# A change to a kernel

A Trainium2 kernel in raw Bass. Each change is traced through the code before it is run; then its result is given, and at the end why.

## The inputs

From the reference program:

~~~python
D_MODEL = 1024
BATCH = 1
SEQ = 512
DEPTH = 1
MIX_WIDTH = D_MODEL
DIFF_WIDTH = MIX_WIDTH // 2
RET_WIDTH = MIX_WIDTH - DIFF_WIDTH
N_DIFF_HEADS = 4
DIFF_V_DIM = DIFF_WIDTH // N_DIFF_HEADS
DIFF_QK_DIM = DIFF_V_DIM // 2
N_RET_HEADS = 4
RET_V_DIM = RET_WIDTH // N_RET_HEADS
RET_QK_DIM = RET_V_DIM // 2
DIFF_QK_COLS = N_DIFF_HEADS * 2 * DIFF_QK_DIM
RET_QK_COLS = N_RET_HEADS * RET_QK_DIM
SPLIT_SIZES = (DIFF_QK_COLS, DIFF_QK_COLS, DIFF_WIDTH, RET_QK_COLS, RET_QK_COLS, RET_WIDTH, RET_WIDTH)
SPLIT_POINTS = (512, 1024, 1536, 1792, 2048, 2560)
IN_COLS = 3072
ROPE_THETA = 500000.0
ROPE_FRACTION = 4
RET_THETA = 10000.0
Q_BLOCK = 128
RET_CHUNK = 128
N_KEYS = 128
N_EXPERTS = N_KEYS * N_KEYS
PEER_HEADS = 8
PEER_TOPK = 16
PEER_KEY_DIM = 256
PEER_TOKEN_BLOCK = 128
EPS = 1e-6
RWKV_HEAD = 64
D_RWKV = D_MODEL // 2
N_RWKV_HEADS = D_RWKV // RWKV_HEAD
DECAY_LORA = 64
AAA_LORA = 64
GATE_LORA = 160
LN_X_EPS = 64e-5
D_CONV = D_MODEL // 2
CONV_WIDTH = 3
def setup_inputs(seed=0):
    out = dict(first_inputs(seed))
    for name, value in second_inputs(seed + 1).items():
        if name != "x":
            out[name + "_2"] = value
    return out
def setup_inputs(seed=0):
    import zlib
    import numpy as np
    out = dict(_drawn_inputs(seed))
    spreads = {}
    factors = {'diff_lambda': 3.791,
     'ret_norm_g': 2.721,
     'b_gate_2': 8.0,
     'w_lora_w_2': 8.0,
     'a0_2': 5.353,
     'k_k_2': 3.568,
     'k_a_2': 3.192,
     'ln_x_w_2': 4.117,
     'ln_x_b_2': 8.0,
     'norm_xattn_2': 8.0,
     'norm_mem_2': 7.927,
     'norm_mlp_2': 6.406}
    for name, (base, spread) in spreads.items():
        noise = np.random.default_rng([zlib.crc32(name.encode()), seed]).standard_normal(out[name].shape)
        drawn = base * np.exp(spread * noise) if base else spread * noise
        out[name] = __import__('jax').numpy.asarray(drawn.astype(out[name].dtype))
    for name, factor in factors.items():
        out[name] = (out[name] * factor).astype(out[name].dtype)
    return out
~~~

## The kernel

This version passes the check below. Parts that the changes do not touch are left out, as marked.

~~~python
import math
import concourse.bass as bass
from concourse import mybir
from contextlib import ExitStack
F32 = mybir.dt.float32
F32R = mybir.dt.float32r
U32 = mybir.dt.uint32
ALU = mybir.AluOpType
ACT = mybir.ActivationFunctionType
AX = mybir.AxisListType
P = 128
T = 512
# ... lines 13 to 29 left out
PICKS = PEER_HEADS * TOPK
# ... lines 31 to 37 left out
GT = 64
# ... lines 39 to 46 left out
        self.sem = ctx.enter_context(nc.semaphore(name))
# ... lines 48 to 54 left out
        self.orders = orders
# ... lines 56 to 79 left out
    def load(self, sp, k, slot, dram, index, free=True):
# ... lines 81 to 121 left out
    def multiply(self, pe, loop, k, per, out, acts, first=True, last=True, chunks=range(C), tokens=T, before_chunk=None):
# ... lines 123 to 134 left out
def build_program(nc, aps, out_t, stop=99):
# ... lines 136 to 139 left out
    rwkv = {k[5:]: v for k, v in aps.items() if k.startswith("rwkv_")}
# ... lines 141 to 143 left out
    with ctx:
# ... lines 145 to 148 left out
        def sb(name, shape, dt=F32, c=None):
            name = fresh(name)
            return (c or ctx).enter_context(nc.sbuf_tensor(name, shape, dt))
# ... lines 152 to 159 left out
        psum = ctx.enter_context(nc.psum_tensor("psum", [P, 8, T], F32))
# ... lines 161 to 293 left out
        def linear(n, acts, evacuate, engine, tokens=T, prologue=False, norm=None, parts=None, more=(), before=None, then=None, along=None):
# ... lines 295 to 300 left out
            def bank(k):
# ... lines 302 to 407 left out
        def scaled(dst, tokens=T):
# ... lines 409 to 545 left out
        with ExitStack() as local, nc.Block() as block:
# ... lines 547 to 663 left out
            def _(dve):
# ... lines 665 to 697 left out
                nc.vector.tensor_reduce(small[:, 2:4], lam_v[:, 0::2, :], AX.X, ALU.add).then_inc(lam_step.sem, 1)
# ... lines 699 to 701 left out
                nc.vector.tensor_scalar(neg_lam, neg_lam, -LAMBDA_INIT, None, ALU.add).then_inc(lam_step.sem, 1)
# ... lines 703 to 707 left out
                for it in range(steps):
# ... lines 709 to 717 left out
                    nc.vector.scalar_tensor_tensor(amap[:, it % 2, :], probs[:, it % 2, 1, :], stats[:, it, 7:8], probs[:, it % 2, 0, :],
                                                   ALU.mult, ALU.add).then_inc(combined.sem, 1)
# ... lines 720 to 728 left out
        with ExitStack() as local, nc.Block() as block:
# ... lines 730 to 778 left out
            def _(act):
                for j in range(HEADS):
                    act.wait_ge(v_turned.sem, TURNS + j + 1)
                    nc.scalar.activation(v_tok[:, j, :], psum[:, 4 + j, :], ACT.Copy).then_inc(v_copied.sem, 1)
# ... lines 783 to 797 left out
                for j in range(HEADS):
                    act.wait_ge(gn_out.sem, gn_out.at(j + 1))
                    nc.scalar.activation(mix_hi[:, j, :], diff_out[:, j, :], ACT.Copy, scale=gain_d).then_inc(split_hi_ready.sem, 1)
# ... lines 801 to 807 left out
            def _(dve):
                def log_decay(h):
                    nc.vector.tensor_scalar(decay[:, h, :], dist[:, 0, :], lgf[:, h:h + 1], None, ALU.mult).then_inc(arg0_ready.sem, 1)
                    dve.wait_ge(arg0_ready.sem, h + 1)
                    nc.vector.scalar_tensor_tensor(decay[:, h, :], dist[:, 1, :], lgf[:, HEADS + h:HEADS + h + 1], decay[:, h, :],
                                                   ALU.mult, ALU.add).then_inc(arg_ready.sem, 1)
# ... lines 814 to 816 left out
                for j, n in enumerate(ret_rotary):
                    dve.wait_ge(rope_cos.sem, ROPES + j + 1)
                    dve.wait_ge(rope_sin.sem, ROPES + j + 1)
                    nc.vector.tensor_tensor(proj[:, n, :], by_cos[:, j, :], by_sin[:, j, :], ALU.add).then_inc(rope_done.sem, 1)
# ... lines 821 to 870 left out
        class Ups:
# ... lines 872 to 880 left out
            def product(self, pe, k):
                self.free_bank(pe, None, k, None)
                weights.multiply(pe, None, k, None, psum[:, self.bank + k % 2, :], (act_hi, act_lo)).then_inc(weights.unit_done.sem, 1)
            def copy(self, act, loop, k, per):
# ... lines 885 to 887 left out
                nc.scalar.activation(self.buffer[:, k % 2, :], psum[:, self.bank + k % 2, :], ACT.Copy).then_inc(up_copied.sem, 1)
# ... lines 889 to 902 left out
        with peer_local, nc.Block() as block:
# ... lines 904 to 913 left out
            place = sb("best_places", [P, PICKS], U32, local)
# ... lines 915 to 951 left out
            def _(act):
                def copy_scores(tile):
# ... lines 954 to 956 left out
                    nc.scalar.activation(scores_sb[:, tile % 2, :, :], psum[:, 0:4, :].rearrange("p b (l n) -> p (b l) n", n=P),
                                         ACT.Copy).then_inc(list_copied.sem, 1)
# ... lines 959 to 965 left out
                for tile in range(TT):
# ... lines 967 to 973 left out
                    nc.scalar.activation(picks_t[:, :, tile * P:(tile + 1) * P], psum[:, 4, 0:3 * P].rearrange("p (r t) -> p r t", r=3),
                                         ACT.Copy).then_inc(picks_copied.sem, 1)
# ... lines 976 to 988 left out
            def _(dve):
                dve.wait_ge(keys_loaded.sem, 32)
                for tile in range(TT):
# ... lines 992 to 1009 left out
                    nc.vector.tensor_tensor(pairs, top_s[:, 0::2, :].unsqueeze(3).to_broadcast([P, PEER_HEADS, TOPK, TOPK]),
                                            top_s[:, 1::2, :].unsqueeze(2).to_broadcast([P, PEER_HEADS, TOPK, TOPK]), ALU.add).then_inc(top.sem, 1)
# ... lines 1012 to 1017 left out
                    for h in range(PEER_HEADS):
                        nc.vector.max_index(place[:, h * TOPK:h * TOPK + 8], best[:, h, 0:8], cand[:, h, :]).then_inc(top.sem, 1)
# ... lines 1020 to 1022 left out
                    for h in range(PEER_HEADS):
                        dve.wait_ge(top.sem, n1 + 1 + 3 * PEER_HEADS + h + 1)
                        nc.vector.max_index(place[:, h * TOPK + 8:(h + 1) * TOPK], best[:, h, 8:16], cand_rest[:, h, :]).then_inc(top.sem, 1)
# ... lines 1026 to 1029 left out
                    nc.vector.tensor_tensor(gates, best[:, :, :], best[:, :, 0:1].to_broadcast([P, PEER_HEADS, TOPK]), ALU.subtract).then_inc(choose.sem, 1)
                    dve.wait_ge(top.sem, n0 + TOP_STEPS)
                    nc.vector.tensor_scalar(place_a[:], place[:], 4, None, ALU.logical_shift_right).then_inc(choose.sem, 1)
                    nc.vector.tensor_scalar(place_b[:], place[:], TOPK - 1, None, ALU.bitwise_and).then_inc(choose.sem, 1)
# ... lines 1034 to 1038 left out
                    for side, one_hots in ((1, first_j), (0, choose)):
                        nc.vector.tensor_tensor(hot[:, side, :, :], iota[:, 0:TOPK].unsqueeze(1).to_broadcast([P, PICKS, TOPK]),
                                                places[:, side, :].unsqueeze(2).to_broadcast([P, PICKS, TOPK]), ALU.is_equal).then_inc(one_hots.sem, 1)
# ... lines 1042 to 1044 left out
                    nc.vector.tensor_reduce(picks[:, 0, :], hot[:, 0, :, :], AX.X, ALU.add).then_inc(choose.sem, 1)
                    dve.wait_ge(second.sem, tile + 1)
                    nc.vector.tensor_reduce(picks[:, 1, :], hot[:, 1, :, :], AX.X, ALU.add).then_inc(choose.sem, 1)
                    dve.wait_ge(gate_exp.sem, tile + 1)
                    nc.vector.tensor_reduce(gate_sum[:, 0, :], gates, AX.X, ALU.add).then_inc(choose.sem, 1)
# ... lines 1050 to 1052 left out
                    nc.vector.tensor_tensor(gates, gates, gate_sum[:, 1, :].unsqueeze(2).to_broadcast([P, PEER_HEADS, TOPK]), ALU.mult).then_inc(choose.sem, 1)
# ... lines 1054 to 1065 left out
        GSTEPS = GT // QUAD
# ... lines 1067 to 1071 left out
        with ExitStack() as local, nc.Block() as block:
# ... lines 1073 to 1134 left out
            def _(act):
                act.sem_inc(gates_stored[0].sem, 16)
                act.sem_inc(gates_stored[1].sem, 16)
                with act.Fori(0, T // LOOP_TOKENS) as i:
                    for u in range(LOOP_UNITS):
                        half = u * C // GSTEPS
                        if u * C % GSTEPS == 0:
                            act.wait_ge(gates_stored[half].sem, i * 16 + 16)
                        weights.hi_step(act, i, u + weights.AHEAD, LOOP_UNITS)
                        for c in range(C):
                            n = u * C + c
                            act.wait_ge(dense_ready.sem, i * LOOP_STEPS + (n + HOTS + 1))
                            nc.scalar.activation(stage[:, half, :, n % GSTEPS * QUAD:(n % GSTEPS + 1) * QUAD],
                                                 psum[:, c % 2, :].rearrange("p (t j) -> p j t", t=QUAD), ACT.Copy).then_inc(dense_copied.sem, 1)
# ... lines 1149 to 1153 left out
            def _(sp):
                load_ups(sp, 0)
                dram, index = weights.source(weights.u0)
                with sp.Fori(0, T // LOOP_TOKENS) as i:
                    for u in range(LOOP_UNITS):
                        weights.load(sp, i * LOOP_UNITS + (u + RING), (weights.u0 + u) % RING, dram, i * LOOP_UNITS + (index + u + RING))
                        ups.store(sp, i, u, LOOP_UNITS)
                        if (u + 1) * C % GSTEPS == 0:
                            half = u * C // GSTEPS
                            sp.wait_ge(dense_copied.sem, i * LOOP_STEPS + ((u + 1) * C + 2))
                            sp.dma_start(gates_dram[i * 2 + half], stage[:, half, :, :].rearrange("p j t -> p (j t)")).then_inc(gates_stored[half].sem, 16)
# ... lines 1165 to 1167 left out
                for half in range(2):
                    sp.wait_ge(gates_stored[half].sem, 16 * (GBLOCKS // 2 + 1))
# ... lines 1170 to 1178 left out
        def feed_forward(groups, acts, function, gates, h_hi, h_lo, raw_act, raw_gated, gate_tile=None, first_group=0):
# ... lines 1180 to 1184 left out
            with nc.Block() as block:
# ... lines 1186 to 1202 left out
                def _(pe):
                    if first:
                        pe.sem_inc(read.sem, RING)
                    with pe.Fori(0, groups) as i:
# ... lines 1207 to 1209 left out
                        for d in range(C):
                            pe.wait_ge(out_free.sem, i * C + (base + d + 1))
                            bank = psum[:, 4 + d % RING, :]
# ... lines 1213 to 1220 left out
                def _(act):
                    def body(i, last):
                        for k in range(per):
# ... lines 1224 to 1227 left out
                            if k < C:
# ... lines 1229 to 1231 left out
                                nc.scalar.activation(h_hi[:, k, :], raw_gated[:, k % 2, :], ACT.Copy).then_inc(ffn_hi.sem, 1)
# ... lines 1233 to 1243 left out
                def _(dve):
                    def body(i, last):
                        for k in range(per):
# ... lines 1247 to 1254 left out
                            if k < C:
# ... lines 1256 to 1259 left out
                                one = raw_act[:, k % 2, :]
                                out = raw_gated[:, k % 2, :]
                                if gates:
                                    one, out = (a.rearrange("p (b t) -> p b t", t=GT) for a in (one, out))
                                nc.vector.tensor_tensor(out, one, other, ALU.mult).then_inc(gated.sem, 1)
# ... lines 1265 to 1269 left out
                            else:
                                d = k - C
                                dve.wait_ge(w.unit_done.sem, i * per + w.done(k))
                                nc.vector.tensor_tensor(x[:, d, :], x[:, d, :], psum[:, 4 + d % RING, :], ALU.add).then_inc(out_free.sem, 1)
# ... lines 1274 to 1285 left out
        def stored_groups(local):
# ... lines 1287 to 1290 left out
            with nc.Block() as block:
# ... lines 1292 to 1336 left out
                def _(act):
# ... lines 1338 to 1340 left out
                    def inner(i, c):
# ... lines 1342 to 1346 left out
                        nc.scalar.activation(inner_hi[:, c, :], group[:, c, :], ACT.Copy).then_inc(ffn_hi.sem, 1)
# ... lines 1348 to 1367 left out
                def _(dve):
# ... lines 1369 to 1378 left out
                    def add(i, d):
                        dve.wait_ge(w.unit_done.sem, w.done(last_group[d]) if i is None else i * C + w.done(first + d))
                        nc.vector.tensor_tensor(x[:, d, :], x[:, d, :], psum[:, 4 + d % RING, :], ALU.add).then_inc(out_free.sem, 1)
# ... lines 1382 to 1441 left out
        def load_rwkv(sp):
            for dst, src in ((vecs[:, 0:40], rwkv["vectors"]), (block_ones[:], rwkv["block_ones"]), (block_avg[:], rwkv["block_average"]),
                             (lora[:, 0, :], rwkv["lora_wa"]), (lora[:, 1, :], rwkv["lora_g"][0:P, :]),
                             (lora[0:32, 2, :], rwkv["lora_g"][P:P + 32, :]), (w0_row[:, :], rwkv["w0"]), (sum_masks[:, :, :], rwkv["sum_masks"])):
                sp.dma_start(dst, src).then_inc(rwkv_loaded.sem, 16)
# ... lines 1447 to 1450 left out
        with ExitStack() as local:
# ... lines 1452 to 1461 left out
            def shift(n):
                nc.vector.wait_ge(shift_diff.sem, n + 2)
                nc.vector.scalar_tensor_tensor(R(n), diff[:, n % 2, :], mu[:, n:n + 1], R(n), ALU.mult, ALU.add).then_inc(shifted.sem, 1)
# ... lines 1465 to 1489 left out
        with ExitStack() as local, nc.Block() as block:
# ... lines 1491 to 1505 left out
            def _(pe):
# ... lines 1507 to 1514 left out
                def lora_products(first):
                    for tile in range(first, first + 2):
                        tokens, j = slice(1 + tile * P, 1 + (tile + 1) * P), tile
# ... lines 1518 to 1532 left out
                def decay_sums(j):
                    for pair in range(2):
# ... lines 1535 to 1538 left out
                            pe.wait_ge(scalar_read.sem, count(scalar_reads, "sums", n - 4))
                        for half in range(2):
                            tile = 2 * pair + half
                            mm = nc.tensor.matmul(psum[:, n % 4, half * 2 * P:(half + 1) * 2 * P], decay_in[:, tile, j * P:(j + 1) * P],
# ... lines 1543 to 1573 left out
            def _(act):
# ... lines 1575 to 1590 left out
                def decays(j):
                    for pair in range(2):
# ... lines 1593 to 1597 left out
                        span = slice(2 * pair * P, 2 * (pair + 1) * P)
                        def two(buf):
                            return buf[:, j % 2, span].rearrange("p (h t) -> p h t", h=2)
                        nc.scalar.activation(two(till), sums[:, :, 0, :], ACT.Exp, scale=-KAPPA)
                        nc.scalar.activation(two(back), sums[:, :, 0, :], ACT.Exp, scale=KAPPA)
                        nc.scalar.activation(two(before), sums[:, :, 1, :], ACT.Exp, scale=-KAPPA)
# ... lines 1604 to 1630 left out
            def _(dve):
# ... lines 1632 to 1636 left out
                def k_steps(first):
# ... lines 1638 to 1641 left out
                    for j in pair:
                        dve.wait_ge(vector_step.sem, count(vector_steps, "factor", j))
                        nc.vector.scalar_tensor_tensor(R(K_ + j), factor[:, j % 2, :], 1.0, R(K_ + j), ALU.add, ALU.mult).then_inc(vector_step.sem, 1)
# ... lines 1645 to 1659 left out
                    dve.wait_ge(scalar_read.sem, count(scalar_reads, "sums", 2 * j + 1))
# ... lines 1661 to 1672 left out
                def convolve(j):
# ... lines 1674 to 1676 left out
                    for behind, tap in ((1, 1), (2, 0)):
                        dve.wait_ge(conv_acc.sem, 3 * j + behind)
                        nc.vector.scalar_tensor_tensor(conv_out[:, j, behind:T], u[:, 0:T - behind], taps[:, j, tap:tap + 1], conv_out[:, j, behind:T],
                                                       ALU.mult, ALU.add).then_inc(conv_acc.sem, 1)
# ... lines 1681 to 1733 left out
        LEVELS = 6
        HALVES = 2 * LEVELS
        pair_mm, pair_done = sig("pair_products_ready"), sig("pair_products_masked")
        inverse_first, inverse_t_first = sig("first_inverse_ready"), sig("first_inverse_t_ready")
        part_ready, times_l, prod_copied = sig("joining_blocks_ready"), sig("l_times_inverse_ready"), sig("l_times_inverse_copied")
        joined, inverse_stepped, stepped = sig("joined_blocks_ready"), sig("inverse_stepped"), sig("inverse_t_stepped")
        unit_added = sig("inverse_t_first_step")
        x0_mm, x0_copied, sa_mm, sa_copied = sig("x0_ready"), sig("x0_copied"), sig("sa_ready"), sig("sa_copied")
        y_mm, y_copied, state_mm, state_done, state_step = sig("y_ready"), sig("y_copied"), sig("state_product_ready"), sig("state_updated"), sig("state_step")
        chunk_masks_loaded = sig("chunk_masks_loaded")
        INVERSE, LOWER, LAK, LRB, LRK = range(5)
        pair_order = [(0, n) for n in range(5)]
        for c in range(TT):
            if c + 1 < TT:
                pair_order += [(c + 1, INVERSE), (c + 1, LOWER)]
            if c:
                pair_order += [(c, LAK), (c, LRB), (c, LRK)]
# ... lines 1751 to 1760 stand in the diff
            x0 = sb("chunk_x0", [P, 8, 64], F32, local)
            sa = sb("chunk_sa", [P, 8, 64], F32, local)
            def at_head(h):
                return (h % 2) * 4 + h // 2
            def rows(h):
                return slice(64 * (h % 2), 64 * (h % 2) + 64)
            def both(b):
                return psum[:, b:b + 2, :].rearrange("p b (h t) -> p (b h) t", t=P)
            def half(buf, g):
# ... lines 1770 to 1789 stand in the diff
                    mm.then_inc(pair_mm.sem, 1)
                def turn_vk(c, b):
                    for n, get in enumerate((lambda j: R(V_ + j), lambda j: R(K_ + j))):
                        for j in range(4):
                            mm = nc.tensor.transpose(psum[:, b + n, j * P:(j + 1) * P], get(j)[:, c * P:(c + 1) * P], ident[:])
                    mm.then_inc(tok_turned.sem, 1)
                def turn_b(c, b):
                    for j in range(4):
                        mm = nc.tensor.transpose(psum[:, b, j * P:(j + 1) * P], bb[:, j, c * P:(c + 1) * P], ident[:])
                    mm.then_inc(tok_turned.sem, 1)
# ... lines 1800 to 1814 stand in the diff
                    for g in range(2):
                        n = c * HALVES + 2 * l + g
                        pe.wait_ge(prod_copied.sem, n + 1)
                        if n >= 2:
                            pe.wait_ge(stepped.sem, n - 1)
# ... lines 1820 to 1831 stand in the diff
                        return psum[:, h % 2, (h // 2) * 64:(h // 2 + 1) * 64]
                    if c:
                        for h in range(8):
                            nc.tensor.matmul(out(h), a_(h, c), state[rows(h), h // 2, :], start=h < 2, stop=False)
                    for h in range(8):
                        mm = nc.tensor.matmul(out(h), lak[:, at_head(h), :], v_t[:, h * 64:(h + 1) * 64], start=not c and h < 2, stop=h >= 6)
# ... lines 1838 to 1844 stand in the diff
                    def out(h):
                        return psum[rows(h), h % 2, (h // 2) * P:(h // 2 + 1) * P]
                    if c:
                        for h in range(8):
                            nc.tensor.matmul(out(h), state[rows(h), h // 2, :], r_(h, c), start=h < 2, stop=False)
                    for h in range(8):
                        nc.tensor.matmul(out(h), sa[:, at_head(h), :], lrb[:, at_head(h), :], start=not c and h < 2, stop=False)
                    for h in range(8):
                        mm = nc.tensor.matmul(out(h), v_t[:, h * 64:(h + 1) * 64], lrk[:, at_head(h), :], start=False, stop=h >= 6)
                    mm.then_inc(y_mm.sem, 1)
                def state_products(c):
                    for h in range(8):
                        out = psum[rows(h), 2 + h % 2, (h // 2) * 64:(h // 2 + 1) * 64]
                        nc.tensor.matmul(out, b_t[:, h * 64:(h + 1) * 64], sa[:, at_head(h), :], start=True, stop=False)
                        mm = nc.tensor.matmul(out, k_t[:, h * 64:(h + 1) * 64], v_t[:, h * 64:(h + 1) * 64], start=False, stop=True)
                    mm.then_inc(state_mm.sem, 1)
                def after(c, s):
                    if c:
                        if s == 0:
                            pe.wait_ge(pair_done.sem, pairs_until(c, LOWER) if c == 1 else pairs_until(c - 1, LRK))
# ... lines 1865 to 1868 left out
                        if s == 1:
                            pe.wait_ge(x0_copied.sem, c)
                            pe.wait_ge(stepped.sem, HALVES * c)
# ... lines 1872 to 1877 left out
                    if c + 1 < TT:
                        if s == 4:
                            if c:
                                pe.wait_ge(y_copied.sem, c)
                            else:
                                pe.wait_ge(pair_done.sem, pairs_until(0, LRK))
                            pair(c + 1, INVERSE)
                        if s == 5:
                            if c:
                                pe.wait_ge(state_step.sem, 2 * c - 1)
                            pair(c + 1, LOWER)
                    if 0 < c < TT:
                        if s == 6:
                            if c + 1 < TT:
                                pe.wait_ge(pair_done.sem, pairs_until(c + 1, INVERSE))
# ... lines 1893 to 1895 left out
                        if s == 7:
                            if c + 1 < TT:
                                pe.wait_ge(pair_done.sem, pairs_until(c + 1, LOWER))
# ... lines 1899 to 1901 left out
                        if s == 8:
                            pe.wait_ge(pair_done.sem, pairs_until(c, LAK))
                            pair(c, LRK)
                        if s == 9:
                            pe.wait_ge(pair_done.sem, pairs_until(c, LRB))
                            turn_vk(c, 2)
                        if s == 10:
                            pe.wait_ge(pair_done.sem, pairs_until(c, LRK))
                            turn_b(c, 0)
                pair(0, INVERSE)
                pair(0, LOWER)
                turn_vk(0, 4)
                turn_b(0, 6)
                for n in (LAK, LRB, LRK):
                    pe.wait_ge(pair_done.sem, n - 1)
                    pair(0, n)
                pe.wait_ge(tok_copied.sem, 2)
                for c in range(TT):
                    for l in range(LEVELS):
# ... lines 1921 to 1927 left out
            def _(act):
                def turned(c):
                    b = 2 if c else 4
                    act.wait_ge(tok_turned.sem, 2 * c + 1)
                    nc.scalar.activation(by_token[:, 0:2, :], psum[:, b:b + 2, :], ACT.Copy).then_inc(tok_copied.sem, 1)
                def turned_b(c):
                    act.wait_ge(tok_turned.sem, 2 * c + 2)
                    nc.scalar.activation(b_t, psum[:, 0 if c else 6, :], ACT.Copy).then_inc(tok_copied.sem, 1)
                def after(c, s):
                    if c:
                        if s == 0:
                            act.wait_ge(x0_mm.sem, c)
                            nc.scalar.activation(x0[:, :, :].rearrange("p (g h) v -> p g (h v)", g=2), psum[:, 0:2, 0:256], ACT.Copy).then_inc(x0_copied.sem, 1)
                        if s == 1:
                            act.wait_ge(sa_mm.sem, c)
                            nc.scalar.activation(sa[:, :, :].rearrange("p h v -> p (h v)"), psum[:, 2, :], ACT.Copy).then_inc(sa_copied.sem, 1)
                        if s == 2:
                            act.wait_ge(y_mm.sem, c)
                            for g in range(2):
                                part_rows = slice(64 * g, 64 * g + 64)
                                copied = nc.scalar.activation(y[part_rows, :, (c - 1) * P:c * P], bank4(g)[part_rows, :, :], ACT.Copy)
                            copied.then_inc(y_copied.sem, 1)
                    if 0 < c < TT:
                        if s == 9:
                            turned(c)
                        if s == 10:
                            turned_b(c)
                turned(0)
                turned_b(0)
                for c in range(TT):
# ... lines 1958 to 1988 stand in the diff
            @block.vector
            def _(dve):
# ... lines 1991 to 2001 stand in the diff
                        part_rows = slice(64 * g, 64 * g + 64)
                        new = psum[part_rows, 2 + g, 0:256].rearrange("p (h v) -> p h v", v=64)
                        if c:
                            step = nc.vector.tensor_tensor(state[part_rows, :, :], state[part_rows, :, :], new, ALU.add)
                        else:
                            step = nc.vector.tensor_copy(state[part_rows, :, :], new)
                    step.then_inc(state_step.sem, 1)
                    dve.wait_ge(state_step.sem, 2 * c + 1)
                    nc.vector.tensor_tensor(state[:, :, :], state[:, :, :], mid_decay[:, 1, :, c].unsqueeze(2).to_broadcast([P, 4, 64]),
                                            ALU.mult).then_inc(state_step.sem, 1)
                    dve.wait_ge(state_step.sem, 2 * c + 2)
                    nc.vector.tensor_tensor(state[:, :, :], state[:, :, :], mid_decay[:, 0, :, c + 1].unsqueeze(2).to_broadcast([P, 4, 64]),
                                            ALU.mult).then_inc(state_done.sem, 1)
                def after(c, s):
                    if s == 3 and c:
                        step_state(c - 1)
                    if c + 1 < TT:
                        if s == 4:
                            masked(c + 1, INVERSE)
                        if s == 5:
                            masked(c + 1, LOWER)
                            unit_diagonal(c + 1)
                    if c:
                        if s == 6:
                            masked(c, LAK)
                        if s == 7:
# ... lines 2028 to 2034 stand in the diff
                for n in (LAK, LRB, LRK):
                    masked(0, n)
                for c in range(TT):
                    for l in range(LEVELS):
                        after(c, 2 * l)
# ... lines 2040 to 2047 stand in the diff
            for j in range(4):
                cols = slice(j * P, (j + 1) * P)
                nc.tensor.matmul(psum[:, 4 + j, :], lora[:, 1, cols], R(G_), start=True, stop=False)
                nc.tensor.matmul(psum[:, 4 + j, :], lora[0:32, 2, cols], rw[0:32, G_ + 1, 1:T + 1], start=False, stop=True).then_inc(gate_product.sem, 1)
        def finish_y(dve):
            for j in range(4):
                dve.wait_ge(gn_out.sem, gn_out.at(j + 1))
                nc.vector.tensor_scalar(y[:, j, :], y[:, j, :], lnw[:, j:j + 1], lnb[:, j:j + 1], ALU.mult, ALU.add).then_inc(out_step.sem, 1)
            for j in range(4):
                dve.wait_ge(out_step.sem, j + 1)
                nc.vector.tensor_tensor(y[:, j, :], y[:, j, :], bonus[:, j, :], ALU.add).then_inc(out_step.sem, 1)
# ... lines 2059 to 2080 left out
        with ExitStack() as local, nc.Block() as block:
# ... lines 2082 to 2116 left out
            def _(act):
                for n, (hi, lo, c, part, gain) in enumerate(operands):
                    nc.scalar.activation(hi[:, c, :], part, ACT.Copy, scale=1.0 if gain is None else gain).then_inc(pre_hi.sem, 1)
                act.wait_ge(gate_bias_loaded.sem, 16)
                act.sem_inc(gate_a.sem, 2)
                with act.Fori(0, C // turn) as i:
                    for q in range(turn):
# ... lines 2124 to 2131 left out
                        nc.scalar.activation(inner_hi[:, bass.ds(i * turn + q, 1), :], merged[:, q % 2, :].unsqueeze(1), ACT.Copy).then_inc(merged_hi_ready.sem, 1)
            @block.vector
            def _(dve):
                for n, (hi, lo, c, part, gain) in enumerate(operands):
                    dve.wait_ge(pre_hi.sem, pre_hi.at(n + 1))
                    if gain is None:
                        nc.vector.tensor_tensor(lo[:, c, :], part, hi[:, c, :].bitcast(F32), ALU.subtract).then_inc(pre_lo.sem, 1)
                    else:
                        nc.vector.scalar_tensor_tensor(lo[:, c, :], part, gain, hi[:, c, :].bitcast(F32),
                                                       ALU.mult, ALU.subtract).then_inc(pre_lo.sem, 1)
                with dve.Fori(0, C // turn) as i:
                    for q in range(turn):
# ... lines 2144 to 2152 left out
                        nc.vector.tensor_tensor(merged[:, q % 2, :], gated_b[:, 0, :], gated_b[:, 1, :], ALU.add).then_inc(merged_f.sem, 1)
                        dve.wait_ge(merged_hi_ready.sem, i * turn + (q + 1))
                        nc.vector.tensor_tensor(inner_lo[:, bass.ds(i * turn + q, 1), :], merged[:, q % 2, :].unsqueeze(1),
# ... lines 2156 to 2159 left out
        def add_to_x(loop, k, bank):
            return nc.vector.tensor_tensor(x[:, at(loop, k), :], x[:, at(loop, k), :], bank, ALU.add)
# ... lines 2162 to 2193 left out
        with ExitStack() as local, nc.Block() as block:
# ... lines 2195 to 2239 left out
            def _(act):
                for n in range(2 * MT):
                    act.wait_ge(v_m_turned.sem, n + 1)
                    nc.scalar.activation(v_m[:, n // 2, (n % 2) * T:(n % 2 + 1) * T], psum[:, 4 + n % 2, :], ACT.Copy).then_inc(v_m_copied.sem, 1)
# ... lines 2244 to 2250 left out
                for it in range(XH * TT):
# ... lines 2252 to 2257 left out
                    nc.scalar.activation(pr_t[:, h % 2, :, tile * P:(tile + 1) * P], psum[:, 3, 0:M].rearrange("p (m t) -> p m t", m=MT),
                                         ACT.Copy).then_inc(x_copied.sem, 1)
                    if tile == TT - 1:
                        for e in range(2):
                            act.wait_ge(x_out.sem, 2 * h + e + 1)
                            nc.scalar.activation(out_f[:, 2 * h + e, :], psum[:, 6 + e, :], ACT.Copy).then_inc(x_out_copied.sem, 1)
# ... lines 2264 to 2299 left out
def constants():
# ... lines 2301 to 2303 left out
    def rope(inv, dim, block):
        half = len(inv)
# ... lines 2306 to 2324 left out
    blocks = np.kron(np.eye(2, dtype=f), np.ones((64, 64), f))
# ... lines 2326 to 2397 left out
def kernel(**inputs):
# ... lines 2399 to 2403 left out
    aps = {k: nc.dram_tensor("in_" + k, v.shape, mybir.dt.from_np(v.dtype), kind="ExternalInput").ap() for k, v in arrays.items()}
# ... lines 2405 to 2409 left out
~~~

## The check

Each version is built for the chip and then run in the instruction-level simulator with its race detector on. The run must end, and the outputs must be finite and agree with the reference within bounds. A version can fail by a data race, a semaphore race, a deadlock, NaN or inf, wrong values, a read of memory that it has not written, or a refusal by the build. The simulator fills memory that was never written with NaN and refuses most reads of bytes that still belong to an earlier tile.

## Change 1, to the kernel above

~~~diff
--- before.py
+++ after.py
@@ -1751,10 +1751,13 @@
         def pairs_until(c, n):
             return pair_order.index((c, n)) + 1
         with ExitStack() as local, nc.Block() as block:
-            masks = sb("chunk_masks", [P, 11, P], F32, local)
-            lak, lrb, lrk, prod, part = (sb(n, [P, 8, P], F32, local) for n in (
-                "chunk_lak", "chunk_lrb", "chunk_lrk", "chunk_l_inverse", "chunk_l_part"))
-            lows, invs, invs_t = ([sb(n, [P, 8, P], F32, local) for _ in range(2)] for n in ("chunk_l_t", "chunk_inverse", "chunk_inverse_t"))
+            B = P // 2
+            masks = sb("chunk_masks", [P, 2, P], F32, local)
+            block_masks = sb("block_masks", [P, 11, B], F32, local)
+            lak, lrb, lrk, inv_t_all = (sb(n, [P, 8, P], F32, local) for n in ("chunk_lak", "chunk_lrb", "chunk_lrk", "chunk_inverse_t_all"))
+            prod, part = (sb(n, [P, 8, B], F32, local) for n in ("chunk_l_inverse", "chunk_l_part"))
+            lows, crosses, invs, invs_t = ([sb(n, [P, 8, B], F32, local) for _ in range(2)] for n in (
+                "chunk_l_t", "chunk_l_t_across", "chunk_inverse", "chunk_inverse_t"))
             by_token = sb("rwkv_by_token", [P, 3, T], F32, local)
             v_t, k_t, b_t = by_token[:, 0, :], by_token[:, 1, :], by_token[:, 2, :]
             state = sb("state", [P, 4, 64], F32, local)
@@ -1770,20 +1773,44 @@
                 return buf[:, 4 * g:4 * g + 4, :]
             def bank4(b):
                 return psum[:, b, :].rearrange("p (h t) -> p h t", t=P)
+            def blocks4(b):
+                return psum[:, b, 0:4 * B].rearrange("p (h t) -> p h t", t=B)
+            def blocks8(b, place=0):
+                return psum[:, b:b + 2, place * 4 * B:(place + 1) * 4 * B].rearrange("p e (h t) -> p e h t", t=B)
+            def by_parity(buf):
+                return buf.rearrange("p (e h) t -> p e h t", e=2)
             def mask(m, n):
                 return masks[:, m, :].unsqueeze(1).to_broadcast([P, n, P])
+            def block_mask(m, n):
+                return block_masks[:, m, :].unsqueeze(1).to_broadcast([P, n, B])
+            def of(b):
+                return slice(b * B, (b + 1) * B)
             def pair_bank(n):
                 return 2 * (n % 2)
             @block.sync
             def _(sp):
-                sp.dma_start(masks[:, :, :], rwkv["chunk_masks"]).then_inc(chunk_masks_loaded.sem, 16)
+                for b in range(2):
+                    sp.dma_start(block_masks[of(b), :, :], rwkv["chunk_masks"][of(b), :, of(b)]).then_inc(chunk_masks_loaded.sem, 16)
+                sp.dma_start(masks[:, :, :], rwkv["chunk_masks"][:, 0:2, :]).then_inc(chunk_masks_loaded.sem, 16)
             @block.tensor
             def _(pe):
                 def a_(h, c): return kk[rows(h), h // 2, c * P:(c + 1) * P]
                 def b_(h, c): return bb[rows(h), h // 2, c * P:(c + 1) * P]
                 def k_(h, c): return rw[rows(h), K_ + h // 2, 1 + c * P:1 + (c + 1) * P]
                 def r_(h, c): return rw[rows(h), R_ + h // 2, 1 + c * P:1 + (c + 1) * P]
+                def blocks_of_pair(c, n):
+                    one, two = ((a_, b_), (b_, a_))[n]
+                    blocks = [(0, 0, 0), (1, 1, 0)] + [(0, 1, 1)] * (n == LOWER)
+                    for left, right, place in blocks:
+                        for h in range(8):
+                            cols = slice((4 * place + h // 2) * B, (4 * place + h // 2 + 1) * B)
+                            mm = nc.tensor.matmul(psum[of(left), pair_bank(n) + h % 2, cols], one(h, c)[:, of(left)], two(h, c)[:, of(right)],
+                                                  start=True, stop=True)
+                    mm.then_inc(pair_mm.sem, 1)
                 def pair(c, n):
+                    if n in (INVERSE, LOWER):
+                        blocks_of_pair(c, n)
+                        return
                     one, two = ((a_, b_), (b_, a_), (k_, a_), (b_, r_), (k_, r_))[n]
                     for h in range(8):
                         mm = nc.tensor.matmul(both(pair_bank(n))[:, at_head(h), :], one(h, c), two(h, c), start=True, stop=True)
@@ -1800,15 +1827,21 @@
                 def times_inverse(c, l):
                     low, inv = lows[c % 2], invs[c % 2]
                     for g in range(2):
-                        n = c * HALVES + 2 * l + g
-                        pe.wait_ge(part_ready.sem, n + 1)
+                        if l < LEVELS - 1:
+                            pe.wait_ge(part_ready.sem, (c * (LEVELS - 1) + l) * 2 + g + 1)
                         if l == 0:
                             pe.wait_ge(inverse_first.sem, c + 1)
                         else:
                             pe.wait_ge(inverse_stepped.sem, (c * (LEVELS - 1) + l - 1) * 2 + g + 1)
                         for h in range(g, 8, 2):
-                            mm = nc.tensor.matmul(psum[:, 4 + g, (h // 2) * P:(h // 2 + 1) * P], part[:, at_head(h), :], inv[:, at_head(h), :],
-                                                  start=True, stop=True)
+                            cols = slice((h // 2) * B, (h // 2 + 1) * B)
+                            if l < LEVELS - 1:
+                                for b in range(2):
+                                    mm = nc.tensor.matmul(psum[of(b), 4 + g, cols], part[of(b), at_head(h), :], inv[of(b), at_head(h), :],
+                                                          start=True, stop=True)
+                            else:
+                                mm = nc.tensor.matmul(psum[of(1), 4 + g, cols], crosses[c % 2][of(0), at_head(h), :], inv[of(0), at_head(h), :],
+                                                      start=True, stop=True)
                         mm.then_inc(times_l.sem, 1)
                 def join(c, l):
                     inv_t = invs_t[c % 2]
@@ -1820,12 +1853,19 @@
                         if l == 0:
                             pe.wait_ge(inverse_t_first.sem, c + 1)
                         for h in range(g, 8, 2):
-                            mm = nc.tensor.matmul(psum[:, 6 + g, (h // 2) * P:(h // 2 + 1) * P], prod[:, at_head(h), :], inv_t[:, at_head(h), :],
-                                                  start=True, stop=True)
+                            cols = slice((h // 2) * B, (h // 2 + 1) * B)
+                            if l < LEVELS - 1:
+                                for b in range(2):
+                                    mm = nc.tensor.matmul(psum[of(b), 6 + g, cols], prod[of(b), at_head(h), :], inv_t[of(b), at_head(h), :],
+                                                          start=True, stop=True)
+                            else:
+                                mm = nc.tensor.matmul(psum[of(0), 6 + g, cols], prod[of(1), at_head(h), :], inv_t[of(1), at_head(h), :],
+                                                      start=True, stop=True)
                         if l < LEVELS - 1:
                             for h in range(g, 8, 2):
-                                mm = nc.tensor.matmul(psum[:, 4 + g, (h // 2) * P:(h // 2 + 1) * P], inv_t[:, at_head(h), :], prod[:, at_head(h), :],
-                                                      start=True, stop=True)
+                                for b in range(2):
+                                    mm = nc.tensor.matmul(psum[of(b), 4 + g, (h // 2) * B:(h // 2 + 1) * B], inv_t[of(b), at_head(h), :],
+                                                          prod[of(b), at_head(h), :], start=True, stop=True)
                         mm.then_inc(joined.sem, 1)
                 def x0_products(c):
                     def out(h):
@@ -1838,7 +1878,7 @@
                     mm.then_inc(x0_mm.sem, 1)
                 def sa_products(c):
                     for h in range(8):
-                        mm = nc.tensor.matmul(psum[:, 2, at_head(h) * 64:(at_head(h) + 1) * 64], invs_t[c % 2][:, at_head(h), :], x0[:, at_head(h), :],
+                        mm = nc.tensor.matmul(psum[:, 2, at_head(h) * 64:(at_head(h) + 1) * 64], inv_t_all[:, at_head(h), :], x0[:, at_head(h), :],
                                               start=True, stop=True)
                     mm.then_inc(sa_mm.sem, 1)
                 def y_products(c):
@@ -1958,31 +1998,37 @@
                     for l in range(LEVELS):
                         for g in range(2):
                             act.wait_ge(times_l.sem, c * HALVES + 2 * l + g + 1)
-                            nc.scalar.activation(half(prod, g), bank4(4 + g), ACT.Copy).then_inc(prod_copied.sem, 1)
+                            made = slice(0, P) if l < LEVELS - 1 else of(1)
+                            nc.scalar.activation(half(prod, g)[made, :, :], blocks4(4 + g)[made, :, :], ACT.Copy).then_inc(prod_copied.sem, 1)
                         after(c, 2 * l)
                         after(c, 2 * l + 1)
+                    act.wait_ge(stepped.sem, c * HALVES + 2 * (LEVELS - 1))
+                    for b in range(2):
+                        nc.scalar.activation(inv_t_all[of(b), :, of(b)], invs_t[c % 2][of(b), :, :], ACT.Copy)
                 for s in range(3):
                     after(TT, s)
             @block.gpsimd
             def _(pool):
                 def first(c):
                     pool.wait_ge(pair_done.sem, pairs_until(c, LOWER))
-                    nc.gpsimd.tensor_tensor(invs_t[c % 2][:, :, :], lows[c % 2][:, :, :], mask(8, 8), ALU.mult).then_inc(unit_added.sem, 1)
+                    nc.gpsimd.tensor_tensor(invs_t[c % 2][:, :, :], lows[c % 2][:, :, :], block_mask(8, 8), ALU.mult).then_inc(unit_added.sem, 1)
                     pool.wait_ge(unit_added.sem, c + 1)
-                    nc.gpsimd.tensor_tensor(invs_t[c % 2][:, :, :], invs_t[c % 2][:, :, :], mask(10, 8), ALU.add).then_inc(inverse_t_first.sem, 1)
+                    nc.gpsimd.tensor_tensor(invs_t[c % 2][:, :, :], invs_t[c % 2][:, :, :], block_mask(10, 8), ALU.add).then_inc(inverse_t_first.sem, 1)
                 def joining(c, l):
                     for g in range(2):
-                        n = c * HALVES + 2 * l + g
-                        if n >= 2:
-                            pool.wait_ge(times_l.sem, n - 1)
-                        nc.gpsimd.tensor_tensor(half(part, g), half(lows[c % 2], g), mask(2 + l, 4), ALU.mult).then_inc(part_ready.sem, 1)
-                pool.wait_ge(chunk_masks_loaded.sem, 16)
+                        if l:
+                            pool.wait_ge(times_l.sem, c * HALVES + 2 * (l - 1) + g + 1)
+                        elif c:
+                            pool.wait_ge(times_l.sem, (c - 1) * HALVES + 2 * (LEVELS - 2) + g + 1)
+                        nc.gpsimd.tensor_tensor(half(part, g), half(lows[c % 2], g), block_mask(2 + l, 4), ALU.mult).then_inc(part_ready.sem, 1)
+                nc.gpsimd.memset(inv_t_all[:, :, :], 0.0)
+                pool.wait_ge(chunk_masks_loaded.sem, 48)
                 for c in range(TT):
                     if c:
                         first(c)
                     else:
                         pool.wait_ge(pair_done.sem, pairs_until(0, LOWER))
-                    for l in range(LEVELS):
+                    for l in range(LEVELS - 1):
                         joining(c, l)
                         if l == 0 and c == 0:
                             first(0)
@@ -1991,11 +2037,16 @@
                 def masked(c, n):
                     dst, m = ((invs[c % 2], 9), (lows[c % 2], 0), (lak, 0), (lrb, 1), (lrk, 1))[n]
                     dve.wait_ge(pair_mm.sem, pairs_until(c, n))
+                    if n == LOWER:
+                        nc.vector.tensor_copy(by_parity(crosses[c % 2][of(0), :, :]), blocks8(pair_bank(n), 1)[of(0), :, :, :])
+                    if n in (INVERSE, LOWER):
+                        nc.vector.tensor_tensor(by_parity(dst[:, :, :]), blocks8(pair_bank(n)), by_parity(block_mask(m, 8)), ALU.mult).then_inc(pair_done.sem, 1)
+                        return
                     nc.vector.tensor_tensor(dst[:, :, :], both(pair_bank(n)), mask(m, 8), ALU.mult).then_inc(pair_done.sem, 1)
                 def unit_diagonal(c):
                     inv = invs[c % 2]
                     dve.wait_ge(pair_done.sem, pairs_until(c, INVERSE))
-                    nc.vector.tensor_tensor(inv[:, :, :], inv[:, :, :], mask(10, 8), ALU.add).then_inc(inverse_first.sem, 1)
+                    nc.vector.tensor_tensor(inv[:, :, :], inv[:, :, :], block_mask(10, 8), ALU.add).then_inc(inverse_first.sem, 1)
                 def step_state(c):
                     dve.wait_ge(state_mm.sem, c + 1)
                     for g in range(2):
@@ -2028,7 +2079,7 @@
                             masked(c, LRB)
                         if s == 8:
                             masked(c, LRK)
-                dve.wait_ge(chunk_masks_loaded.sem, 16)
+                dve.wait_ge(chunk_masks_loaded.sem, 48)
                 masked(0, INVERSE)
                 masked(0, LOWER)
                 unit_diagonal(0)
@@ -2040,8 +2091,10 @@
                         for g in range(2):
                             dve.wait_ge(joined.sem, c * HALVES + 2 * l + g + 1)
                             if l < LEVELS - 1:
-                                nc.vector.tensor_tensor(half(invs[c % 2], g), half(invs[c % 2], g), bank4(4 + g), ALU.add).then_inc(inverse_stepped.sem, 1)
-                            nc.vector.tensor_tensor(half(invs_t[c % 2], g), half(invs_t[c % 2], g), bank4(6 + g), ALU.add).then_inc(stepped.sem, 1)
+                                nc.vector.tensor_tensor(half(invs[c % 2], g), half(invs[c % 2], g), blocks4(4 + g), ALU.add).then_inc(inverse_stepped.sem, 1)
+                                nc.vector.tensor_tensor(half(invs_t[c % 2], g), half(invs_t[c % 2], g), blocks4(6 + g), ALU.add).then_inc(stepped.sem, 1)
+                            else:
+                                nc.vector.tensor_copy(half(inv_t_all, g)[of(0), :, of(1)], blocks4(6 + g)[of(0), :, :]).then_inc(stepped.sem, 1)
                         after(c, 2 * l + 1)
         gate_product, out_step = sig("rwkv_gate_ready"), sig("rwkv_out_step")
         def gate_products(pe):
~~~

### Trace

1. Hunks in order.
- Buffers: `masks` becomes [P,2,P]; new `block_masks` [P,11,64], `inv_t_all` [P,8,P], `crosses`; `prod`, `part`, `lows`, `invs`, `invs_t` shrink to [P,8,64].
- Helpers `blocks4`, `blocks8`, `by_parity`, `block_mask`, `of`; three mask DMAs on `chunk_masks_loaded`.
- PE `blocks_of_pair`: 64-column blocks of INVERSE and LOWER into banks 0-3.
- PE `times_inverse` (banks 4, 5) and `join` (banks 6, 7, then 4, 5): a matmul per block b; the last level uses `crosses`; `part_ready` recounted.
- `sa_products` reads `inv_t_all` instead of `invs_t`.
- ACT: narrower `prod` copy; two new copies `invs_t` to `inv_t_all` after a wait on `stepped`.
- Pool: block masks, five levels, new `times_l` waits, `memset(inv_t_all)`, wait 48.
- DVE: copy into `crosses`, block-masked products, wait 48, last level copies banks 6, 7 into `inv_t_all`.

2. Space: per partition the old tiles take 5632 + 11×4096 bytes; the new take 1024 + 2816 + 4×4096 + 10×2048. The total shrinks.

3. Masks: three DMAs give 3×16 = 48, and both readers wait for 48, the full count. The two `block_masks` DMAs cover partitions 0-63 and 64-127. Closed.

4. `part_ready`: Pool increments 5×2 = 10 per chunk. PE waits (c×5+l)×2+g+1: c=0,l=0 gives 1, 2; c=1,l=2 gives 15, 16; c=3,l=4 gives 39, 40, the total. Overwriting `part`: at c=0,l=1 Pool waits `times_l` 1, 2, the level-0 readers; at c=1,l=0 it waits 9, 10, level 4 of chunk 0, the last reader of `part`. `times_l`, `joined`, `prod_copied` and `stepped` still count 12 per chunk, and `inverse_stepped` 10. No count is unreachable.

5. `blocks_of_pair`: one(h,c)[:, of(left)] is 64×64 on partitions rows(h). Even heads write bank pair_bank(n), odd heads the next bank, so each bank sees one row tile. Place 0 fills columns 0-255 on both partition halves; place 1 fills columns 256-511 of partitions 0-63, exactly what the `crosses` copy reads after `pair_mm`. That copy carries no increment. The Trainium skill, "PSUM — Partial Sum Buffer", states that the VectorE queue is strict FIFO, which is issue order; the `pair_done` increment sits on the following `tensor_tensor`, so PE's reads of `crosses` at l=5 and its reuse of banks 2, 3 rest on that later instruction. A weak link, late in chunk 0.

6. `times_inverse`, l<5: are two row tiles aimed at one bank? For c=0,l=0,g=0,h=0: b=0 reads partitions 0-63 and writes psum[0:64, 4, 0:64]; b=1 reads partitions 64-127 and writes psum[64:128, 4, 0:64]. The row tiles differ, the bank is the same and no wait lies between them. The same page quotes the vendor that different row tiles cannot access one bank at the same time and that software must synchronise them; the measured error was for one bank × quadrant. Here b=0 takes quadrants 0-1 and b=1 quadrants 2-3, so the measured collision does not apply, while the quoted rule by bank does. The printed passing code keeps row parity equal to bank parity in `x0_products`, `y_products` and `state_products`; this change drops that. Possible conflict from the first level, and again in `join`. At l=5 each bank has one row tile: of(0) into bank 4+g, of(1) into bank 6+g.

7. Accumulation: every new matmul has start=True, stop=True on its own columns, so cleared bits harm no sum. ACT copies columns 0-255 of bank 4+g, all partitions for l<5 and partitions 64-127 at l=5; both were written. DVE at l=5 reads partitions 0-63 of bank 6+g, as written by `join`.

8. Writers of `inv_t_all` before `sa_products` reads all of it:
- lower-left block [64:128, :, 0:64]: only `nc.gpsimd.memset(inv_t_all[:, :, :], 0.0)`;
- upper-right block: DVE copy at l=5, with `stepped` 12c+11, 12c+12;
- diagonal blocks: the two ACT copies.

9. The memset has no increment of its own. The next Pool increments are `part_ready` on later instructions. The Trainium skill, "GPSIMD Engine Reference", states that each core runs its share in turn and that an instruction completes when all eight cores are done, so `part_ready` 1 plausibly follows the memset, and PE, then ACT and DVE, follow that. The order exists only through a later instruction.

10. ACT diagonal copies, input side: `act.wait_ge(stepped.sem, c * HALVES + 2 * (LEVELS - 1))` is 10 for c=0, 46 for c=3: the level-4 additions, the last writes of `invs_t`. Closed.

11. Output side: `nc.scalar.activation(inv_t_all[of(b), :, of(b)], invs_t[c % 2][of(b), :, :], ACT.Copy)` increments nothing. The reader is in PE's after(c+1, 1): `pe.wait_ge(x0_copied.sem, c)` and `pe.wait_ge(stepped.sem, HALVES * c)`. `stepped` 12 covers the DVE copy only. `x0_copied` 1 comes from ACT's after(1, 0), queued behind the diagonal copies of chunk 0 and the two `prod` copies of chunk 1, level 0. For the last chunk, after(TT, 0) directly follows the copies and waits `x0_mm` 4. So PE's read is linked to the copies only by ACT queue order plus the increment of a later instruction. The passing code relies on this form only within one loop (`copied.then_inc(y_copied...)` after two copies), which proves nothing here; the Trainium skill does not say outright that a later ScalarE completion implies an earlier one. With a FIFO engine it is likely. The call of `sa_products` itself (lines 1872 to 1877) is left out.

12. Overwrite of `inv_t_all` in chunk 1 against `sa_products(0)`: ACT waits `sa_mm` 1 in after(1, 1) before its chunk-1 copies; DVE's l=5 copy waits `joined` 23, a later PE matmul, and matmuls complete in program order. Closed.

13. Overwrite of `invs_t[0]` by Pool `first(2)` against ACT's read at the end of chunk 0: Pool waits `pair_done` for (2, LOWER), which PE issues at after(1,5), behind `x0_copied` 1. Same indirect link as step 11.

14. Values: levels 0-4 use masks 2 to 6 inside the 64-blocks, if those masks are block-diagonal (constants left out). At l=5: `crosses` = b[0:64]ᵀa[64:128], the unmasked upper-right block of the transposed L, wholly inside a strict triangle. Product = L21·inv11 on partitions 64-127; join = (L21·inv11)ᵀ·inv_t22, the upper-right block of the transposed inverse. The old term was added to zero there. A sign carried by mask 0 or mask 7 would be lost; their values are not printed.

15. Legality: Pool touches SBUF only; DVE operands have one PSUM input at most, `blocks8` gives three free dims, start partitions are 0 or 64. Nothing certain to be refused.

16. Weighing. Counts and coverage close. The first open risk, met at chunk 0, level 0 on every schedule, is step 6: back-to-back matmuls of two row tiles into bank 4 with no wait, against the rule by bank, softened only by the differing quadrants. Behind it stand the unsignalled memset, `crosses` copy and diagonal copies, and then the unseen mask signs. The forecast is a race-class failure, a PSUM bank conflict first, with a pass the next most likely result.

Verdict before the run: it fails with a data race (chance of passing: 42 in 100).

### Result

The version passed the check. It also gave the right result on a Trainium2 chip.

## Why change 1 passed

A near version failed with a data race:

~~~text
PsumBankConflict: PSUM bank conflict (core 0): PE WRITE(psum) and the earlier PE WRITE(psum) both use PSUM bank 0, partitions 0-31, and nothing orders them: the earlier instruction is PE instruction #8773 and engine PE is only synchronized with PE instructions through #8772. PSUM collision: two Tensor Engine matmuls from different row tiles (stationary operands at SBUF partitions 0 and 64, tiling mode 64x64) write the same PSUM bank quadrant (partitions 0-63 and 0-63) without ordering. The PE array runs different row tiles of one tiling mode concurrently; on trn2 this is NRT error 1004 (PSUM_COLLISION) at 4 or more fp32 columns per matmul and silently wrong sums at 1-2 columns.
[cut]
~~~

From that version to this one (the hunks that bear on the fault; one other is left out):

~~~diff
--- before.py
+++ after.py
@@ -1776,6 +1776,8 @@
             def blocks4(b):
                 return psum[:, b, 0:4 * B].rearrange("p (h t) -> p h t", t=B)
-            def blocks8(b):
-                return psum[:, b, :].rearrange("p (h t) -> p h t", t=B)
+            def blocks8(b, place=0):
+                return psum[:, b:b + 2, place * 4 * B:(place + 1) * 4 * B].rearrange("p e (h t) -> p e h t", t=B)
+            def by_parity(buf):
+                return buf.rearrange("p (e h) t -> p e h t", e=2)
             def mask(m, n):
                 return masks[:, m, :].unsqueeze(1).to_broadcast([P, n, P])
@@ -1800,9 +1802,9 @@
                     one, two = ((a_, b_), (b_, a_))[n]
                     blocks = [(0, 0, 0), (1, 1, 0)] + [(0, 1, 1)] * (n == LOWER)
-                    for h in range(0, 8, 2):
-                        for left, right, bank in blocks:
-                            for e in range(2):
-                                mm = nc.tensor.matmul(psum[of(left), pair_bank(n) + bank, at_head(h + e) * B:(at_head(h + e) + 1) * B],
-                                                      one(h + e, c)[:, of(left)], two(h + e, c)[:, of(right)], start=True, stop=True)
+                    for left, right, place in blocks:
+                        for h in range(8):
+                            cols = slice((4 * place + h // 2) * B, (4 * place + h // 2 + 1) * B)
+                            mm = nc.tensor.matmul(psum[of(left), pair_bank(n) + h % 2, cols], one(h, c)[:, of(left)], two(h, c)[:, of(right)],
+                                                  start=True, stop=True)
                     mm.then_inc(pair_mm.sem, 1)
                 def pair(c, n):
@@ -2037,7 +2039,7 @@
                     dve.wait_ge(pair_mm.sem, pairs_until(c, n))
                     if n == LOWER:
-                        nc.vector.tensor_copy(crosses[c % 2][of(0), :, :], blocks8(pair_bank(n) + 1)[of(0), :, :])
+                        nc.vector.tensor_copy(by_parity(crosses[c % 2][of(0), :, :]), blocks8(pair_bank(n), 1)[of(0), :, :, :])
                     if n in (INVERSE, LOWER):
-                        nc.vector.tensor_tensor(dst[:, :, :], blocks8(pair_bank(n)), block_mask(m, 8), ALU.mult).then_inc(pair_done.sem, 1)
+                        nc.vector.tensor_tensor(by_parity(dst[:, :, :]), blocks8(pair_bank(n)), by_parity(block_mask(m, 8)), ALU.mult).then_inc(pair_done.sem, 1)
                         return
                     nc.vector.tensor_tensor(dst[:, :, :], both(pair_bank(n)), mask(m, 8), ALU.mult).then_inc(pair_done.sem, 1)
~~~

The tightest place is the PE's PSUM writes, because every new 64×64 matmul belongs to a row tile, with operands at partition 0 or 64. The deciding rule is that two row tiles of one tiling mode must not write the same bank × quadrant unordered. The message states it, and the Trainium skill, "PSUM — Partial Sum Buffer", reports it as measured. The vendor sentence quoted there is wider and speaks of the whole bank; the message applies the quadrant form.

In the near version, `psum[of(left), pair_bank(n) + bank, ...]` with `for e in range(2)` sent an even head (rows 0-63) and an odd head (rows 64-127) into one bank on the same output partitions. For INVERSE, block (0, 0, 0), that is bank 0, partitions 0-63 twice, which matches the message. It names no source line, but among the printed lines that differ only this pair writes bank 0, partitions 0-63, from two 64×64 row tiles.

This version writes `psum[of(left), pair_bank(n) + h % 2, cols]`. Since `rows(h)` also follows `h % 2`, each bank receives one row tile. The old `pair` was protected the same way: `at_head(h)` in `both(...)` puts even heads in the first bank and odd heads in the second.

In `times_inverse` and `join`, two row tiles share a bank, but `psum[of(b), 4 + g, cols]` keeps them on quadrants 0-1 and 2-3. The chip result, separately from the simulator pass, was right.

The trace in hindsight. Step 6 found the closing fact, "b=0 takes quadrants 0-1 and b=1 quadrants 2-3, so the measured collision does not apply", and step 16 still ranked it as the first fault, "softened only by the differing quadrants". It assumed that the vendor's by-bank sentence outweighs the page's measured unit and stated rule, bank × quadrant. The output slice `psum[of(b), 4 + g, cols]` follows the operand slice `of(b)`, so in levels 0 to 4 the two row tiles never share a quadrant; `join` does the same in banks 6 + g and 4 + g. At level 5 the slices cross (operands at `of(0)`, output `psum[of(1), 4 + g, cols]`), but each bank then has one row tile, issued after the waits on `inverse_stepped` and `stepped` for level 4.

Step 5 closed the real hazard correctly. Steps 5, 9, 11 and 13 called the unsignalled `crosses` copy, memset and diagonal copies weak; all stand in the passing version and raised no race, each having a later increment on its own queue.

Step 11 is false in "only within one loop": in `decays`, `two(till)`, `two(back)` and `two(before)` carry no increment either. Step 6 is also wrong to list `state_products` among the row-tile examples: its operands `b_t[:, ...]`, `k_t[:, ...]`, `sa[:, ...]` and `v_t[:, ...]` span all 128 partitions, so of its partitions only the output's follow the head. The counts 48, 40, 10 and 46 recount correctly.

To carry over. When a matmul is split into 64×64 tiles, list operand start partition, bank and output partitions for each unordered pair: different row tiles on the same bank and quadrant collide, while here a shared bank with disjoint quadrants ran clean.
